# A change to a kernel

A Trainium2 kernel in raw Bass. Each change is traced through the code before it is run; then its result is given, and at the end why.

## The inputs

From the reference program:

~~~python
D_MODEL = 1024
BATCH = 1
SEQ = 256
DEPTH = 2
N_HEADS = 16
HEAD_DIM = D_MODEL // N_HEADS
ROPE_THETA = 10000.0
NORM_EPS = 1e-6
PLE_DIM = 256
N_MIXERS = 2
N_MOBA_LAYERS = (DEPTH + 1) // 2
N_NSA_LAYERS = DEPTH // 2
NEG_INF = -1e30
FORCE_SCORE = 1e30
MOBA_BLOCK = 256
MOBA_TOPK = 3
MOBA_Q_CHUNK = 16
MOBA_IN = 4 * D_MODEL
NSA_KV_GROUPS = 4
NSA_HEADS_PER_GROUP = N_HEADS // NSA_KV_GROUPS
NSA_KV_DIM = NSA_KV_GROUPS * HEAD_DIM
NSA_N_BRANCH = 3
CMP_LEN = 32
CMP_STRIDE = 16
CMP_HIDDEN = 4 * HEAD_DIM
SEL_BLOCK = 64
SEL_TOPN = 16
WINDOW = 512
NSA_Q_CHUNK = 64
NSA_IN = D_MODEL + 2 * NSA_N_BRANCH * NSA_KV_DIM + NSA_N_BRANCH * N_HEADS + D_MODEL
N_MEM = 256
RMS_EPS = 1e-6
MAX_POS_OFFSET = 1024
MASK_VALUE = -1e30
SSM_GROUPS = 32
SSM_GROUP_CH = 16
SSM_WIDTH = SSM_GROUPS * SSM_GROUP_CH
SSM_STATE = 64
MLA_HEADS = 8
MLA_Q_RANK = 512
MLA_KV_RANK = 256
MLA_NOPE = 64
MLA_ROPE = 32
MLA_V = 64
MLA_WIDTH = MLA_HEADS * MLA_V
Q_BLOCK = 128
HG_HEADS = 4
HG_DK = 128
def setup_inputs(seed=0):
    out = dict(first_inputs(seed))
    for name, value in second_inputs(seed + 1).items():
        if name != "x":
            out[name + "_2"] = value
    return out
def setup_inputs(seed=0):
    import zlib
    import numpy as np
    out = dict(_drawn_inputs(seed))
    spreads = {}
    factors = {'norm_gain': 8.0,
     'moba_q_gain': 8.0,
     'moba_k_gain': 8.0,
     'nsa_q_gain': 8.0,
     'nsa_k_gain': 8.0,
     'nsa_cmp_pe': 3.075,
     'ple_gate_gain': 64.0,
     'ssm_lam_re_2': 64.0,
     'ssm_lam_im_2': 32.344,
     'ssm_b_re_2': 44.424,
     'ssm_b_im_2': 44.496,
     'ssm_c_re_2': 45.224,
     'ssm_c_im_2': 45.072,
     'ssm_log_step_2': 33.856,
     'mla_q_norm_2': 8.0,
     'mla_kv_norm_2': 6.324,
     'hg_lb_2': 21.792,
     'hg_g_norm_2': 22.144,
     'norm_cross_2': 8.0,
     'norm_mem_2': 6.224,
     'ssm_d_2': 8.0,
     'ssm_w_glu_2': 8.0,
     'norm_ffn_2': 8.0,
     'ffn_w_gate_up_2': 3.691,
     'ffn_w_down_2': 3.707}
    for name, (base, spread) in spreads.items():
        noise = np.random.default_rng([zlib.crc32(name.encode()), seed]).standard_normal(out[name].shape)
        drawn = base * np.exp(spread * noise) if base else spread * noise
        out[name] = __import__('jax').numpy.asarray(drawn.astype(out[name].dtype))
    for name, factor in factors.items():
        out[name] = (out[name] * factor).astype(out[name].dtype)
    return out
~~~

## The kernel

This version passes the check below. Parts that the changes do not touch are left out, as marked.

~~~python
from contextlib import ExitStack
import numpy as np
import concourse.bass as bass
from concourse import mybir
from concourse.alu_op_type import AluOpType as ALU
F32 = mybir.dt.float32
F32R = mybir.dt.float32r
I32 = mybir.dt.int32
I8 = mybir.dt.int8
ACT = mybir.ActivationFunctionType
AX = mybir.AxisListType
P = 128
D = 1024
T = 256
TT = T // P
KD = D // P
# ... lines 17 to 19 left out
RING = 6
UNIT = 2048
BANKS = 8
# ... lines 23 to 25 left out
H, HD = 16, 64
KV = 4
NCMP = 15
NCP = 16
# ... lines 30 to 39 left out
V1 = dict(norm0=0, norm1=8, ple0=16, ple1=24, pe=32)
V2 = dict(mix=0, cross=8, mem=16, ffn=24, q=32, kv=36, lb0=38, lb1=42, hgn=46, skip=47,
# ... lines 42 to 49 left out
    def at(self, name, l):
        if not self.known:
            return 1
        value, in_layer = self.known["marks"][name]
        return value + l * self.layer if in_layer else value
# ... lines 55 to 57 left out
        self.lines, self.groups, self.evacs = {}, {}, {}
        self.in_layer = False
        self.bank_layer = known["bank_layer"] if known else [0] * BANKS
class Hand:
    def __init__(self, prog, name, bank_evac):
        self.p, self.line, self.bank_evac = prog, prog.lines[name], bank_evac
        self.l = 0
    def step(self, ins, mark=None):
        self.line.count += 1
        if mark is not None:
            self.line.mark(mark, self.p.in_layer)
    def last(self):
        return self.line.count + self.l * self.line.layer if self.p.in_layer else self.line.count
    def at(self, who, mark):
        return self.p.lines[who].at(mark, self.l)
    def bank(self, key):
        return self.p.groups[key][0]
    def evac_value(self, key):
        bank, value, in_layer = self.p.groups[key]
        return value + self.l * self.p.bank_layer[bank] if in_layer else value
    def evacuations(self, *keys):
        last = {}
        for key in keys:
            bank, value, _ = self.p.groups[key]
            if bank not in last or value > self.p.groups[last[bank]][1]:
                last[bank] = key
        return [(self.bank_evac[bank], self.evac_value(key)) for bank, key in last.items()]
    def evacuated(self, key, ins):
        self.p.evacs[key] = self.p.evacs.get(key, 0) + 1
def kview(w, k0, nk, c0, nc):
    return w[k0 * P:(k0 + nk) * P, c0:c0 + nc].rearrange("(k p) n -> p k n", p=P)
def weight_plan_first(A):
# ... lines 90 to 93 left out
    def ple(i):
# ... lines 95 to 154 left out
def slot_loads(plan, i):
    return sum(1 for j in range(i % RING, i + 1, RING) if plan[j] is not None)
# ... lines 157 to 170 left out
def build(nc, A, out, known, looped):
    plan1 = weight_plan_first(A)
    plan2 = [weight_plan_layer(A, l) for l in range(DEPTH)]
    prog = Program(known)
    with ExitStack() as ctx:
        def sb(name, shape, dt=F32):
            return ctx.enter_context(nc.sbuf_tensor(name, shape, dt))
        def sem(name):
            return ctx.enter_context(nc.semaphore(name))
        banks = [ctx.enter_context(nc.psum_tensor(f"bank{i}", [P, 512], F32)) for i in range(BANKS)]
        bank_evac = [sem(f"bank_evac{i}") for i in range(BANKS)]
        unit_ready = [sem(f"unit_ready{i}") for i in range(RING)]
# ... lines 183 to 186 left out
        pe_done = sem("pe_done")
        act_done = sem("act_done")
        dve_done = sem("dve_done")
        pool_done = sem("pool_done")
        for name in ("pe", "dve", "act", "pool", "sp"):
            prog.lines[name] = Line(known["lines"][name] if known else None)
        ring = sb("ring", [P, RING, UNIT])
        x = sb("x", [P, TT, D])
        xn = sb("xn", [P, TT, D])
        hT = sb("hT", [P, KD, T])
# ... lines 197 to 209 left out
        vt = sb("vt", [P, P])
# ... lines 211 to 231 left out
        arena = arena_scope.enter_context(nc.sbuf_tensor("arena", [P, ARENA], F32))
        top = {"at": 0, "most": 0}
        def take(*shape, at=None):
            n = int(np.prod(shape))
            a = top["at"] if at is None else at
            if at is None:
                top["at"] += n
            assert a + n <= ARENA, (a + n, ARENA)
            v = arena[:, a:a + n]
            if len(shape) == 2:
                v = v.rearrange("p (a b) -> p a b", a=shape[0])
            if len(shape) == 3:
                v = v.rearrange("p (a b c) -> p a b c", a=shape[0], b=shape[1])
            if len(shape) == 4:
                v = v.rearrange("p (a b c d) -> p a b c d", a=shape[0], b=shape[1], c=shape[2])
            return v
        qk = take(2, TT, H, HD)
# ... lines 249 to 257 stand in the diff
        gl_s = take(TT, H, 3)
# ... lines 259 to 271 stand in the diff
                  for i in range(2)]
        mem_in = zs.rearrange("p k t -> p (k t)").rearrange("p (t d) -> p t d", t=TT)
        top["most"] = top["at"]
        oT1 = qk[:, 0, :, :, :].rearrange("p t h d -> p (t h d)").rearrange("p (k t) -> p k t", k=KD)
# ... lines 276 to 278 left out
        top["at"] = 0
        gates = take(3 * KD, T)
# ... lines 281 to 343 left out
        nfin = hT[:, 0:4, :].rearrange("p k t -> p (k t)")
        m_tmp2 = hsq.rearrange("p t h d -> p (t h d)").rearrange("p (a b) -> p a b", a=2)
        top["most"] = max(top["most"], top["at"])
        arena_scope.close()
        def over_arena(name, at, shape):
            with ExitStack() as scope:
# ... lines 350 to 355 stand in the diff
        h_high = over_arena("h_high", 3 * KD * T + 4 * UNIT, [P, KD, T])
        h_low = over_arena("h_low", 3 * KD * T + 4 * UNIT + KD * T, [P, KD, T])
        at_f = 3 * KD * T + 4 * UNIT + 2 * KD * T
        f_tmp = arena[:, at_f:at_f + 4 * 512].rearrange("p (a b) -> p a b", a=4)
        gu_low = over_arena("gu_low", GU_LOW, [P, FF // P, T])
        assert at_f + 4 * 512 <= work + 2 * SB * (T + 1) + 64 and GU_LOW + FF // P * T <= ARENA
        ffn_first = [u is not None and u[0] == "fg" for u in plan2[0]].index(True)
# ... lines 363 to 375 left out
        def is_split(n):
            return ffn_first <= n < ffn_first + ffn_units
        prog.lines["sp"].layer_now = 0
        def in_layers(e, eng, body, before=lambda: None):
# ... lines 380 to 398 left out
        def _(pe):
# ... lines 400 to 402 left out
            unit_at = {"n": 0, "plan": plan1, "base": [0] * RING, "layer": [0] * RING}
            for s in range(RING):
                unit_at["layer"][s] = slot_loads(plan2[0], len(plan2[0]) - RING + s)
            def opened(key, evacs):
                b = turn[0] % BANKS
                turn[0] += 1
                if total[b] > 0 or prog.in_layer:
                    pe.wait_ge(bank_evac[b], total[b] + e.l * prog.bank_layer[b]
                               if prog.in_layer else total[b])
                total[b] += evacs
                prog.groups[key] = (b, total[b], prog.in_layer)
                assert key not in prog.evacs
                prog.evacs[("want", key)] = evacs
                return banks[b]
            def closed(key, ins):
                e.step(ins.then_inc(pe_done, 1), ("group", key))
            def unit(name):
# ... lines 420 to 425 left out
                pe.wait_ge(unit_ready[s], value + e.l * 16 * unit_at["layer"][s]
# ... lines 427 to 454 left out
            def norm_pe(n, src=x, evacs=2):
                pe.wait_ge(dve_done, e.at("dve", ("scales", n)))
                for j in range(KD // 2):
                    b = opened(("nT", n, j), evacs)
                    for i in range(2):
                        for tt in range(TT):
                            c = 2 * j + i
                            ins = pe.matmul(b[:, T * i + P * tt:T * i + P * (tt + 1)], src[:, tt, c * P:(c + 1) * P],
                                            scales[:, tt, :], start=True, stop=True)
                    closed(("nT", n, j), ins)
# ... lines 465 to 467 left out
            def units_fm(name, key, src, count):
                for i in range(count):
                    w = unit(name)
                    feature_major((key, i), w, src, 8, 0, 2)
                    unit_used()
            def units_tm(name, key, src, count):
                for i in range(count):
# ... lines 475 to 480 stand in the diff
                        scores(i)
                    if 0 <= i - lag < nh:
# ... lines 483 to 486 left out
            def causal_scores(key, q, k):
                b = opened(key, 1)
                pe.matmul(b[:, 0:P], q[:, 0:P], k[:, 0:P], start=True, stop=True)
                ins = pe.matmul(b[:, P:3 * P], q[:, P:T], k[:, 0:T], start=True, stop=True)
                closed(key, ins)
            def causal_moved(key, s):
                transposes(key, [(P * j, s[:, P * j:P * (j + 1)]) for j in range(3)])
# ... lines 494 to 505 stand in the diff
                pe.wait_ge(dve_done, e.at("dve", ("roped", "m", a)))
                src = qk[:, a, :, :, :].rearrange("p t h d -> p t (h d)")
# ... lines 508 to 540 left out
            units_tm("out", "mw", oT1, 4)
            def ple_pe(i):
                transposes(("pT", i), [(T * k + P * tt, p_in[:, i, tt, P * k:P * (k + 1)])
# ... lines 544 to 546 left out
                w = unit("proj")
                for c in range(2):
# ... lines 549 to 562 stand in the diff
                feature_major(("nz", i), unit("z"), hT, 8, 0, 2)
                unit_used()
            for s in range(2):
                pe.wait_ge(pool_done, e.at("pool", ("dup", s)))
                for j in range(2):
                    transposes(("cx", s, j), [(T * i + P * tt, dup[:, s, tt * KV + 2 * j + i, :, :].rearrange("p c d -> p (c d)"))
                                              for i in range(2) for tt in range(TT)], evacs=2)
# ... lines 570 to 649 left out
            def layer(l):
# ... lines 651 to 658 left out
                def gate(i):
# ... lines 660 to 876 left out
                for c in range(2 * n_down):
                    wh, wl = ffn_unit(c)
# ... lines 879 to 891 left out
                for i in range(n_down):
                    wh, wl = ffn_unit(2 * n_down + i)
# ... lines 894 to 912 left out
        def _(act):
            e = Hand(prog, "act", bank_evac)
            before = [None]
            def norm_squares(n, src, pieces=(((), (), (0, 1), 0, D),)):
                if before[0] is not None:
                    act.wait_ge(pe_done, e.at("pe", ("group", ("nT", before[0], KD // 2 - 1))))
# ... lines 919 to 934 left out
            def norm_evac_act(n, gain, dst=hT):
                for j in range(0, KD // 2, 2):
                    act.wait_ge(pe_done, e.at("pe", ("group", ("nT", n, j))))
                    b = banks[e.bank(("nT", n, j))]
                    for i in range(2):
                        k, src = 2 * j + i, b[:, T * i:T * (i + 1)]
                        if gain is None:
                            ins = act.activation(dst[:, k, :], src, ACT.Copy)
# ... lines 943 to 948 stand in the diff
                src = b[0:p, 0:cols] if src is None else src(b)
                if len(dst.shape) == 3 and len(src.shape) == 2:
                    src = src.rearrange("p (a b) -> p a b", a=dst.shape[1])
                if len(dst.shape) == 4 and len(src.shape) == 2:
                    src = src.rearrange("p (a b c) -> p a b c", a=dst.shape[1], b=dst.shape[2])
                e.evacuated(key, act.activation(dst, src, func).then_inc(bank_evac[e.bank(key)], 1))
# ... lines 955 to 960 left out
            def causal_exps(s, slot, c0):
                for tt, (a, b) in enumerate(((0, P), (P, 3 * P))):
                    ins = act.activation(s[:, a:b], s[:, a:b], ACT.Exp, bias=a_max[:, slot, c0 + tt:c0 + tt + 1],
                                         accum_out=a_sum[:, slot, c0 + tt:c0 + tt + 1])
                    yield ins
            act.wait_ge(first_ready, 16 * FIRST_LOADS)
# ... lines 967 to 973 stand in the diff
            e.step(act.activation(cos_t[:, :], tr_b[:, :], ACT.Sin, scale=0.5).then_inc(act_done, 1), "sines")
# ... lines 975 to 980 stand in the diff
                    norm_evac_act("mem", None, memn)
            act.wait_ge(dve_done, e.at("dve", ("hms", "m")))
# ... lines 983 to 994 left out
            def ple_act(i, key):
# ... lines 996 to 1012 stand in the diff
            for j in range(6):
                evac(("nk", j), kvr[:, j, :, :], 512)
                if j == 1:
                    head_root("nq", 32)
            evac(("ng", 0), gl_s[:, :, :, :], 96, ACT.Sigmoid)
            for j, n in enumerate(("ks", "kw")):
# ... lines 1019 to 1053 left out
            def layer(l):
# ... lines 1055 to 1059 left out
                e.step(act.activation(s5v[:, 0, :], vt[:, V2["step"]:V2["step"] + SB], ACT.Exp).then_inc(act_done, 1), "s_step")
# ... lines 1061 to 1066 left out
                e.step(act.activation(s5v[:, 7, :], s5v[:, 4, :], ACT.Sin, scale=0.5).then_inc(act_done, 1), "s_sines")
# ... lines 1068 to 1103 left out
                act.wait_ge(pe_done, e.at("pe", ("group", ("qlT", 0))))
                b = banks[e.bank(("qlT", 0))]
                for i in range(2):
                    e.evacuated(("qlT", 0), act.activation(qlT[:, i, :], b[:, T * i:T * (i + 1)], ACT.Copy,
                                                      scale=vt[:, V2["q"] + i:V2["q"] + i + 1]).then_inc(bank_evac[e.bank(("qlT", 0))], 1))
# ... lines 1109 to 1130 left out
                def between_levels(n):
                    name, j = BETWEEN_LEVELS[n]
                    if name != "mo2":
                        dst, func = (hv, ACT.Copy) if name == "hi" else (hg, ACT.Silu)
# ... lines 1135 to 1147 left out
                for j in range(2):
                    act.wait_ge(pe_done, e.at("pe", ("group", ("hoT", j))))
                    b = banks[e.bank(("hoT", j))]
                    e.evacuated(("hoT", j), act.activation(sT[:, 2 * j:2 * j + 2, :], b[:, :].rearrange("p (a b) -> p a b", a=2),
                                                      ACT.Copy, scale=vt[:, V2["hgn"]:V2["hgn"] + 1]).then_inc(bank_evac[e.bank(("hoT", j))], 1))
# ... lines 1153 to 1158 left out
                def x_exps(h):
# ... lines 1160 to 1162 left out
                    for tt in range(TT):
# ... lines 1164 to 1166 left out
                        if tt:
                            e.evacuated(("xs", h), ins.then_inc(bank_evac[e.bank(("xs", h))], 1))
# ... lines 1169 to 1171 left out
                def ffn_high(c):
                    act.wait_ge(unit_ready[(ffn_first + c) % RING], unit_loaded(ffn_first + c, e.l))
                    act.wait_ge(pe_done, e.at("pe", before_ffn(c)))
                    e.step(act.activation(w_high[:, c % 2, :], ring[:, (ffn_first + c) % RING, :], ACT.Copy).then_inc(act_done, 1), ("high", c))
# ... lines 1176 to 1188 stand in the diff
                    evac(("fg", i), f_tmp[:, i % 4, :], 512, ACT.Silu)
                    ffn_high(2 * i + 2)
# ... lines 1191 to 1193 left out
                    e.step(act.activation(gu_high[:, 2 * i:2 * i + 2, :].rearrange("p a b -> p (a b)"), f_tmp[:, i % 4, :],
                                          ACT.Copy).then_inc(act_done, 1), ("gu_high", i))
# ... lines 1196 to 1202 left out
        def _(dve):
            e = Hand(prog, "dve", bank_evac)
            tt_, ts_, stt_ = dve.tensor_tensor, dve.tensor_scalar, dve.scalar_tensor_tensor
            def norm_dve(n, parts=1):
# ... lines 1207 to 1213 left out
                e.step(dve.reciprocal(st_b[:, :], st_c[:, :]).then_inc(dve_done, 1))
                dve.wait_ge(dve_done, e.last())
# ... lines 1216 to 1221 stand in the diff
                    b = banks[e.bank(("nT", n, j))]
                    for i in range(2):
                        k, src = 2 * j + i, b[:, T * i:T * (i + 1)]
                        if gain is None:
                            ins = dve.tensor_copy(dst[:, k, :], src)
                        else:
                            ins = ts_(dst[:, k, :], src, vt[:, gain + k:gain + k + 1], None, ALU.mult)
                        e.evacuated(("nT", n, j), ins.then_inc(bank_evac[e.bank(("nT", n, j))], 1))
            def evac(key, dst, cols, p=P, src=None):
                dve.wait_ge(pe_done, e.at("pe", ("group", key)))
# ... lines 1232 to 1235 left out
                e.evacuated(key, dve.tensor_copy(dst, src).then_inc(bank_evac[e.bank(key)], 1))
            def reduce_angle(dst, kk, ang, mark):
# ... lines 1238 to 1241 left out
                e.step(stt_(dst, kk, -TWO_PI[0], ang, ALU.mult, ALU.add).then_inc(dve_done, 1))
                dve.wait_ge(dve_done, e.last())
                for part in TWO_PI[1:]:
                    e.step(stt_(dst, kk, -part, dst, ALU.mult, ALU.add).then_inc(dve_done, 1))
                    dve.wait_ge(dve_done, e.last())
                e.step(ts_(dst, dst, PI, -PI, ALU.min, ALU.max).then_inc(dve_done, 1), mark)
                dve.wait_ge(dve_done, e.last())
            def head_norm(n, v, p, count, gain_of, tmp_v):
# ... lines 1250 to 1259 left out
                for part, gain in gain_of:
                    e.step(tt_(part, part, bc(gains[0:p, gain, :], 1, [part.shape[1], HD]), ALU.mult).then_inc(dve_done, 1))
                dve.wait_ge(dve_done, e.last())
            def rope(v, c, s, half, t, mark):
# ... lines 1264 to 1271 left out
                e.step(tt_(x1, t[0], t[1], ALU.subtract).then_inc(dve_done, 1))
# ... lines 1273 to 1284 left out
            def causal_max(bank_key, s, slot, c0, scale):
                dve.wait_ge(pe_done, e.at("pe", ("group", bank_key)))
# ... lines 1287 to 1294 left out
            dve.wait_ge(pe_done, e.at("pe", ("group", "vt1")))
            b = banks[e.bank("vt1")]
            e.evacuated("vt1", dve.tensor_copy(vt[:, 0:64], b[:, 0:64]).then_inc(bank_evac[e.bank("vt1")], 1))
            for s_, v_ in e.evacuations("vt1"):
# ... lines 1299 to 1305 stand in the diff
            dve.wait_ge(dve_done, e.last())
            for tt in range(TT):
# ... lines 1308 to 1315 left out
            dve.wait_ge(dve_done, e.last())
            e.step(ts_(chm[:, 0, 0:1], chm[:, 0, 1:2], -1.0, 1.0, ALU.mult, ALU.add).then_inc(dve_done, 1))
# ... lines 1318 to 1325 stand in the diff
            e.step(ts_(cos_t[:, :], cos_t[:, :], -2.0, 1.0, ALU.mult, ALU.add).then_inc(dve_done, 1))
            dve.wait_ge(dve_done, e.last())
            for s_, v_ in e.evacuations(*[("mq", j) for j in range(4)], *[("mk", j) for j in range(4)]):
# ... lines 1329 to 1339 left out
            def m_scores(h):
                if h >= 3:
                    dve.wait_ge(pe_done, e.at("pe", ("group", ("mp", h - 3))))
# ... lines 1343 to 1346 left out
            def gated_out(key, h):
                if h % 2:
                    j = h // 2
                    dve.wait_ge(pe_done, e.at("pe", ("group", (key, j))))
                    b = banks[e.bank((key, j))]
                    e.evacuated((key, j), tt_(oT1[:, j, :], b[:, 0:T], zs[:, j, :], ALU.mult).then_inc(bank_evac[e.bank((key, j))], 1))
# ... lines 1353 to 1355 left out
            def add_x(key, j):
                dve.wait_ge(pe_done, e.at("pe", ("group", (key, j))))
                b = banks[e.bank((key, j))]
                xs = x[:, :, 256 * j:256 * (j + 1)]
                e.evacuated((key, j), tt_(xs, xs, b[:, :].rearrange("p (t c) -> p t c", t=TT), ALU.add).then_inc(bank_evac[e.bank((key, j))], 1))
            def ple_dve(i, key):
                for j in range(4):
                    add_x(key, j)
# ... lines 1364 to 1371 stand in the diff
                    dve.wait_ge(dve_done, e.last())
                    xs = x[:, :, 256 * j:256 * (j + 1)]
                    e.step(tt_(xs, xs, g_tmp[:, j], ALU.add).then_inc(dve_done, 1), ("x", i))
                    e.line.mark(("x", i, j), False)
# ... lines 1376 to 1382 stand in the diff
                dve.wait_ge(s_, v_)
            v = qkf[:, 0:32, :]
            head_norm("nq", v, P, 32, [(v, 2)], tmp_rows[:, 0:32, :])
            rope(qk[:, 0], cos1, sin1, 32, temps(P, TT, H, 32), ("roped", "n", 0))
            for n, kind, gain in (("ks", 2, 4), ("kw", 4, 5)):
                for s_, v_ in e.evacuations(("nk", kind)):
                    dve.wait_ge(s_, v_)
                v = kvr[:, kind]
                head_norm(n, v, P, 8, [(v, gain)], tmp_rows[:, 0:8, :])
                rope(v.rearrange("p (t g) d -> p t g d", t=TT), cos1, sin1, 32, temps(P, TT, KV, 32), ("roped", n))
            for s in range(2):
                for j in range(2):
                    dve.wait_ge(pe_done, e.at("pe", ("group", ("cx", s, j))))
# ... lines 1396 to 1399 left out
            for s in range(2):
                for s_, v_ in e.evacuations(("cx", s, 0), ("cx", s, 1)):
                    dve.wait_ge(s_, v_)
                for g in range(KV):
                    for a in range(2):
                        src = x2[:, s, g, 16 * a:16 * a + 240].rearrange("p (n j c) -> p j n c", n=NCMP, c=2)[:, :, :, 0]
                        c0 = V1["pe"] + 16 * s + 8 * a
                        e.step(tt_(flat_v[s][:, 8 * a:8 * a + 8, NCMP * g:NCMP * (g + 1)], src,
                                  bc(vt[:, c0:c0 + 8], 2, [8, NCMP]), ALU.add).then_inc(dve_done, 1), ("flat", s))
# ... lines 1409 to 1414 left out
            e.step(dve.tensor_copy(kcd[0:NCMP], bc(v, 2, [KV, 2, HD])).then_inc(dve_done, 1), "ckv")
            def n_scores(h):
                k = h % 3
                if h >= 3:
                    dve.wait_ge(pe_done, e.at("pe", ("group", ("np", h - 3, 2))))
                dve.wait_ge(pe_done, e.at("pe", ("group", ("ns", h, 0))))
# ... lines 1421 to 1442 left out
            def layer(l):
# ... lines 1444 to 1448 left out
                dve.wait_ge(pe_done, e.at("pe", ("group", "vt2")))
                b = banks[e.bank("vt2")]
                e.evacuated("vt2", dve.tensor_copy(vt[:, :], b[:, 0:P]).then_inc(bank_evac[e.bank("vt2")], 1))
# ... lines 1452 to 1638 left out
                for n, L in enumerate(LEVELS, 1):
# ... lines 1640 to 1645 left out
                    e.step(tt_(v[1][:, :, 0:L], ref, v[0][:, :, 0:L], ALU.subtract).then_inc(dve_done, 1), ("sub", L))
# ... lines 1647 to 1691 left out
                def x_scores(h):
                    k = h % 3
                    dve.wait_ge(pe_done, e.at("pe", ("group", ("xs", h))))
# ... lines 1695 to 1700 left out
                    dve.wait_ge(bank_evac[e.bank(("xs", h))], e.evac_value(("xs", h)) - 1)
# ... lines 1702 to 1707 left out
                def ffn_low(c):
                    dve.wait_ge(act_done, e.at("act", ("high", c)))
                    e.step(tt_(w_low[:, c % 2, :], ring[:, (ffn_first + c) % RING, :], w_high[:, c % 2, :].bitcast(F32),
                               ALU.subtract).then_inc(dve_done, 1), ("low", c))
                ffn_low(0)
                ffn_low(1)
                for u in range(2):
                    for tt in range(TT):
                        xs = x[:, tt, 512 * u:512 * (u + 1)]
                        dve.wait_ge(pe_done, e.at("pe", ("group", ("xw", u, tt))))
                        b = banks[e.bank(("xw", u, tt))]
                        e.evacuated(("xw", u, tt), tt_(xs, xs, b[:, :], ALU.add).then_inc(bank_evac[e.bank(("xw", u, tt))], 1))
# ... lines 1720 to 1732 stand in the diff
                        dve.wait_ge(s_, v_)
                    dve.wait_ge(pe_done, e.at("pe", ("group", ("fu", i))))
                    b = banks[e.bank(("fu", i))]
                    e.evacuated(("fu", i), tt_(f_tmp[:, i % 4, :], b[:, :], f_tmp[:, i % 4, :],
# ... lines 1737 to 1740 left out
                    e.step(tt_(gl, f_tmp[:, i % 4, :], gh.bitcast(F32), ALU.subtract).then_inc(dve_done, 1), ("gu", i))
                for c in range(2 * n_down + 2, ffn_units):
                    ffn_low(c)
                for tt in range(TT):
                    for c in range(2):
                        xs = x[:, tt, 512 * c:512 * (c + 1)]
                        dve.wait_ge(pe_done, e.at("pe", ("group", ("fd", tt, c))))
                        b = banks[e.bank(("fd", tt, c))]
                        e.evacuated(("fd", tt, c), tt_(xs, xs, b[:, :], ALU.add).then_inc(bank_evac[e.bank(("fd", tt, c))], 1))
                for s_, v_ in e.evacuations(*[("fd", tt, c) for tt in range(TT) for c in range(2)]):
                    dve.wait_ge(s_, v_)
            def product(key, u, j, branch):
                m, k = 4 * u + 2 * j, j % 2
                dve.wait_ge(pe_done, e.at("pe", ("group", (key, u, j))))
# ... lines 1755 to 1770 left out
        def _(pool):
# ... lines 1772 to 1792 left out
            e.step(pool.memset(kcT, 0.0).then_inc(pool_done, 1))
# ... lines 1794 to 1814 left out
            def scaled(out, src, col):
                return pool.tensor_tensor(out, src, col.to_broadcast([P, src.shape[1]]), ALU.mult)
# ... lines 1817 to 1825 stand in the diff
                e.step(pool.tensor_copy(dup[:, s], bc(kvr[:, s], 2, [TT * KV, 2, HD])).then_inc(pool_done, 1), ("dup", s))
            for a, n in enumerate(("ks", "kw")):
                pool.wait_ge(dve_done, e.at("dve", ("roped", n)))
                pool.wait_ge(pe_done, e.at("pe", ("group", ("cx", a, 1))))
                e.step(pool.tensor_copy(dup[:, a], bc(kvr[:, 2 + 2 * a], 2, [TT * KV, 2, HD])).then_inc(pool_done, 1), ("dup", 2 + a))
# ... lines 1831 to 1842 left out
            def layer(l):
# ... lines 1844 to 1852 left out
                while n < T:
# ... lines 1854 to 1860 left out
                    else:
# ... lines 1862 to 1864 left out
                        e.step(pool.tensor_tensor(c2, c2, tm, ALU.subtract).then_inc(pool_done, 1))
# ... lines 1866 to 1872 left out
                for blk in range(SB):
# ... lines 1874 to 1883 left out
                    e.step(pool.tensor_tensor(x_st[:, k, 0, :], x_tm[:, 0, :], x_tm[:, 1, :], ALU.subtract).then_inc(pool_done, 1))
# ... lines 1885 to 1895 left out
                pool.wait_ge(pe_done, e.at("pe", ("group", ("lo", 3))))
# ... lines 1897 to 1914 left out
                for k in range(KD):
                    e.step(scaled(memT[:, k, :], memn[:, k, :], vt[:, V2["mem"] + k:V2["mem"] + k + 1]).then_inc(pool_done, 1), "memT")
# ... lines 1917 to 1925 left out
        def _(sp):
            e = Hand(prog, "sp", bank_evac)
            def start(dst, src, **how):
                sp.dma_start(dst, src, **how).then_inc(start_ready, 16)
                loads.append(1)
            def first(dst, src):
                sp.dma_start(dst, src).then_inc(first_ready, 16)
                loads.append(1)
            def param(dst, src):
                sp.dma_start(dst, src).then_inc(params_ready, 16)
                loads.append(1)
            def row_view(v):
                return v.rearrange("(r c) -> r c", c=P)
            def load_unit(plan, n, before):
# ... lines 1940 to 1946 stand in the diff
                _, (nk, nc_), src = plan[n]
                s = n % RING
                sp.dma_start(ring[:, s, 0:nk * nc_].rearrange("p (k n) -> p k n", k=nk), src).then_inc(unit_ready[s], 16)
            loads = []
            first(x[:, :, :], A["x"][0].rearrange("(t p) d -> p t d", p=P))
            sp.wait_ge(pool_done, e.at("pool", "rows_clear"))
# ... lines 1953 to 1987 left out
            for n in range(RING, len(plan1)):
                if n == early:
                    sp.wait_ge(pe_done, e.at("pe", ("group", ("no", KD - 1))))
# ... lines 1991 to 1995 left out
            for l in range(DEPTH):
                for n in range(n_layer):
# ... lines 1998 to 2005 left out
                    if n == late and l + 1 < DEPTH:
                        e.l = l
                        for s_, v_ in e.evacuations(("fu", FF // 256 - 1)):
                            sp.wait_ge(s_, v_)
                        params(l + 1)
            e.l = DEPTH - 1
            sp.wait_ge(pe_done, e.at("pe", ("group", ("fu", FF // 256 - 1))))
            sp.dma_start(nfin, A["norm_final_2"].rearrange("(a d) -> a d", a=1).to_broadcast([P, D])).then_inc(out_stored, 16)
            sp.wait_ge(dve_done, e.at("dve", "final"))
            sp.dma_start(out.rearrange("a (t p) d -> p (a t) d", p=P), xn[:, :, :]).then_inc(out_stored, 16)
            sp.wait_ge(out_stored, 32)
# ... lines 2017 to 2030 left out
def kernel(**inputs):
# ... lines 2032 to 2035 left out
    for _ in range(2):
        nc = _bacc.Bacc("TRN2", target_bir_lowering=False, num_devices=1)
        A = {}
        for name in _INS:
            a = arrays[f"in_{name}_dram"]
            A[name] = nc.dram_tensor(f"in_{name}_dram", a.shape, mybir.dt.from_np(a.dtype), kind="ExternalInput").ap()
# ... lines 2042 to 2045 left out
~~~

## The check

Each version is built for the chip and then run in the instruction-level simulator with its race detector on. The run must end, and the outputs must be finite and agree with the reference within bounds. A version can fail by a data race, a semaphore race, a deadlock, NaN or inf, wrong values, a read of memory that it has not written, or a refusal by the build. The simulator fills memory that was never written with NaN and refuses most reads of bytes that still belong to an earlier tile.

## Change 1, to the kernel above

~~~diff
--- before.py
+++ after.py
@@ -249,9 +249,11 @@
         raw = qk[:, 1, :, :, :].rearrange("p t h d -> p (t h d)")
         vf = take(TT, H, HD)
         tmp = take(4, TT * H * HD // 2)
+        qT_at = top["at"]
         qT = take(KD, T)
         kT = take(KD, T)
         zs = take(KD, T)
+        sc_at = top["at"]
         sc = take(3, 832)
         pT = take(3, 1024)
         gains = take(6, HD)
@@ -259,13 +261,14 @@
         w2s = take(2, 2, HD)
         cmp_neg = take(TT, NCP)
         cmp_on = take(TT, NCP)
-        kvr = take(6, TT * KV, HD)
         kcT = take(KV, NCP)
         vcf = take(KV, HD)
+        p_in = take(2, TT, 256)
+        kvr_at = top["at"]
+        kvr = take(6, TT * KV, HD)
         kcf = take(KV, HD)
         hid = take(2, 2, 60)
         kcd = tmp[:, 3, 512:512 + KV * 2 * HD].rearrange("p (a b c) -> p a b c", a=KV, b=2)
-        p_in = take(2, TT, 256)
         dup = take(2, TT * KV, 2, HD)
         x2 = vf.rearrange("p t h d -> p (t h d)").rearrange("p (s g t) -> p s g t", s=2, g=KV)
         flat_v = [sc.rearrange("p a b -> p (a b)")[:, 960 * i:960 * (i + 1)].rearrange("p (j n) -> p j n", j=16)
@@ -350,6 +353,23 @@
                 if at:
                     scope.enter_context(nc.sbuf_tensor(f"{name}_starts", [P, at], F32))
                 return scope.enter_context(nc.sbuf_tensor(name, shape, F32R))
+        in_high = over_arena("in_high", qT_at, [P, KD, T])
+        in_low = over_arena("in_low", qT_at + KD * T, [P, KD, T])
+        q_high = over_arena("q_high", sc_at, [P, 2, UNIT])
+        gate_high = over_arena("gate_high", sc_at - UNIT, [P, 2, UNIT])
+        first_low = over_arena("first_low", kvr_at, [P, 2, UNIT])
+        first_split = [n for n, u in enumerate(plan1)
+                       if u is not None and (u[0] in ("q", "gate") or n < 8)]
+        def first_high(c):
+            return (gate_high if plan1[first_split[c]][0] == "gate" else q_high)[:, c % 2, :]
+        def first_group(c):
+            return ((("mq", "mk", ("pg", 0), "nq", ("pg", 1))[c // 4]), c % 4)
+        def before_first(c):
+            if c in (8, 9):
+                return "mw", 0
+            if c in (16, 17):
+                return "nw", 0
+            return first_group(11 if c == 12 else c - 2)
         gu_high = over_arena("gu_high", 0, [P, FF // P, T])
         w_high = over_arena("w_high", 3 * KD * T, [P, 2, UNIT])
         w_low = over_arena("w_low", 3 * KD * T + 2 * UNIT, [P, 2, UNIT])
@@ -475,6 +495,20 @@
                     w = unit(name)
                     token_major((key, i), w, src, 8, 0, w.shape[2], (0, 1))
                     unit_used()
+            def split_units(cs):
+                for c in cs:
+                    pe.wait_ge(dve_done, e.at("dve", ("first_low", c)))
+                    unit_at["n"] += 1
+                    wh, wl = (t.rearrange("p (k n) -> p k n", k=KD) for t in (first_high(c), first_low[:, c % 2, :]))
+                    key = first_group(c)
+                    b = opened(key, 1)
+                    for tt in range(TT):
+                        o, tok = b[:, 256 * tt:256 * (tt + 1)], slice(tt * P, (tt + 1) * P)
+                        for k in range(KD):
+                            pe.matmul(o, in_high[:, k, tok], wh[:, k, :], start=(k == 0), stop=False)
+                            pe.matmul(o, in_high[:, k, tok], wl[:, k, :], start=False, stop=False)
+                            ins = pe.matmul(o, in_low[:, k, tok], wh[:, k, :], start=False, stop=(k == KD - 1))
+                    closed(key, ins)
             def attention_pe(key, nh, scores, moved, values, lag=2):
                 for i in range(nh + lag + 1):
                     if i < nh:
@@ -494,12 +528,13 @@
             pe.wait_ge(first_ready, 16 * FIRST_LOADS)
             pe.wait_ge(pool_done, e.at("pool", "ident"))
             transposes("vt1", [(0, rows[0:64, :])])
-            norm_pe("n0")
+            norm_pe("n0", evacs=4)
             norm_ready("n0")
-            units_tm("q", "mq", hT, 4)
+            split_units(range(0, 4))
             pe.wait_ge(start_ready, 16 * START_LOADS)
             norm_pe("mem", mem_in)
-            units_tm("k", "mk", hT, 4)
+            split_units(range(4, 8))
+            pe.wait_ge(pool_done, e.at("pool", ("hT", "n0")))
             units_tm("v", "mv", hT, 4)
             units_fm("z", "mz", hT, 4)
             for a in range(2):
@@ -549,14 +584,15 @@
                     for tt in range(TT):
                         token_major(("pj", i, c, tt), w, pT_in, 2, 512 * c, 512, (tt,))
                 unit_used()
-                norm_pe(("pl", i))
+                norm_pe(("pl", i), evacs=4)
                 norm_ready(("pl", i))
-                units_tm("gate", ("pg", i), hT, 4)
+                split_units(range(8 + 8 * i, 12 + 8 * i))
             pT_in = pT.rearrange("p a b -> p (a b)")[:, 0:2 * T].rearrange("p (k t) -> p k t", k=2)
             ple_pe(0)
-            norm_pe("n1")
+            norm_pe("n1", evacs=4)
             norm_ready("n1")
-            units_tm("q", "nq", hT, 4)
+            split_units(range(12, 16))
+            pe.wait_ge(pool_done, e.at("pool", ("hT", "n1")))
             units_tm("kv", "nk", hT, 6)
             units_tm("gl", "ng", hT, 1)
             for i in range(2):
@@ -943,6 +979,22 @@
                         else:
                             ins = act.activation(dst[:, k, :], src, ACT.Copy, scale=vt[:, gain + k:gain + k + 1])
                         e.evacuated(("nT", n, j), ins.then_inc(bank_evac[e.bank(("nT", n, j))], 1))
+            def norm_high(n, gain, dst):
+                for j in range(KD // 2):
+                    act.wait_ge(pe_done, e.at("pe", ("group", ("nT", n, j))))
+                    b = banks[e.bank(("nT", n, j))]
+                    for k in range(2 * j, 2 * j + 2):
+                        ins = act.activation(dst[:, k, :], b[:, T * (k % 2):T * (k % 2 + 1)], ACT.Copy,
+                                             scale=vt[:, gain + k:gain + k + 1])
+                        e.evacuated(("nT", n, j), ins.then_inc(bank_evac[e.bank(("nT", n, j))], 1))
+            def split_high(c):
+                if c >= len(first_split):
+                    return
+                n = first_split[c]
+                act.wait_ge(unit_ready[n % RING], 16 * slot_loads(plan1, n))
+                if c >= 2:
+                    act.wait_ge(pe_done, e.at("pe", ("group", before_first(c))))
+                e.step(act.activation(first_high(c), ring[:, n % RING, :], ACT.Copy).then_inc(act_done, 1), ("first_high", c))
             def evac(key, dst, cols, func=ACT.Copy, p=P, src=None):
                 act.wait_ge(pe_done, e.at("pe", ("group", key)))
                 b = banks[e.bank(key)]
@@ -967,7 +1019,9 @@
             norm_act("n0", x)
             for s_, v_ in e.evacuations("vt1"):
                 act.wait_ge(s_, v_)
-            norm_evac_act("n0", V1["norm0"])
+            norm_high("n0", V1["norm0"], in_high)
+            split_high(0)
+            split_high(1)
             act.wait_ge(start_ready, 16 * START_LOADS)
             act.wait_ge(dve_done, e.at("dve", "reduced"))
             e.step(act.activation(sin_t[:, :], tr_b[:, :], ACT.Sin).then_inc(act_done, 1))
@@ -975,6 +1029,8 @@
             for a, name in ((0, "mq"), (1, "mk")):
                 for j in range(4):
                     evac((name, j), qk[:, a, :, 4 * j:4 * j + 4, :].rearrange("p t h d -> p t (h d)"), 512)
+                    if 4 * a + j + 2 < 8:
+                        split_high(4 * a + j + 2)
                     if name == "mq" and j == 2:
                         norm_act("mem", mem_in)
                 if name == "mq":
@@ -996,17 +1052,25 @@
                 norm_squares(("pl", i), x, [([(key, j)], (), (0, 1), 256 * j, 256) for j in range(4)])
                 evac(("pT", i), pT.rearrange("p a b -> p (a b)")[:, 0:512], 512)
                 norm_root(("pl", i))
+                split_high(8 + 8 * i)
+                split_high(9 + 8 * i)
                 for c in range(2):
                     for tt in range(TT):
                         evac(("pj", i, c, tt), prj[:, tt, 512 * c:512 * (c + 1)], 512)
-                norm_evac_act(("pl", i), V1[f"ple{i}"])
+                norm_high(("pl", i), V1[f"ple{i}"], in_high)
                 for j in range(4):
                     evac((("pg", i), j), g_tmp[:, j, :, :], 512, ACT.Sigmoid)
+                    if j < 2:
+                        split_high(8 + 8 * i + j + 2)
             ple_act(0, "mw")
+            split_high(12)
+            split_high(13)
             norm_act("n1", x, [((), [("x", 0, j)], (0, 1), 256 * j, 256) for j in range(4)])
-            norm_evac_act("n1", V1["norm1"])
+            norm_high("n1", V1["norm1"], in_high)
             for j in range(4):
                 evac(("nq", j), qk[:, 0, :, 4 * j:4 * j + 4, :].rearrange("p t h d -> p t (h d)"), 512)
+                if j < 2:
+                    split_high(12 + j + 2)
             def head_root(n, c):
                 act.wait_ge(dve_done, e.at("dve", ("hms", n)))
                 e.step(act.activation(hs_c[:, 0:c], hs_b[:, 0:c], ACT.Sqrt).then_inc(act_done, 1), ("hrt", n))
@@ -1176,13 +1240,7 @@
                 ffn_high(0)
                 ffn_high(1)
                 norm_act("n4", x, [([("xw", u, tt)], (), (tt,), 512 * u, 512) for u in range(2) for tt in range(TT)])
-                for j in range(KD // 2):
-                    act.wait_ge(pe_done, e.at("pe", ("group", ("nT", "n4", j))))
-                    b = banks[e.bank(("nT", "n4", j))]
-                    for k in range(2 * j, 2 * j + 2):
-                        ins = act.activation(h_high[:, k, :], b[:, T * (k % 2):T * (k % 2 + 1)], ACT.Copy,
-                                             scale=vt[:, V2["ffn"] + k:V2["ffn"] + k + 1])
-                        e.evacuated(("nT", "n4", j), ins.then_inc(bank_evac[e.bank(("nT", "n4", j))], 1))
+                norm_high("n4", V2["ffn"], h_high)
                 for i in range(n_down):
                     if i >= 4:
                         act.wait_ge(dve_done, e.at("dve", ("gu", i - 4)))
@@ -1216,6 +1274,18 @@
                 if n != "nf":
                     for tt in range(TT):
                         e.step(ts_(scales[:, tt, :], ident[:, :], st_b[:, tt:tt + 1], None, ALU.mult).then_inc(dve_done, 1), ("scales", n))
+            def norm_low(n, gain, high, low_):
+                for j in range(KD // 2):
+                    dve.wait_ge(bank_evac[e.bank(("nT", n, j))], e.evac_value(("nT", n, j)) - 2)
+                    b = banks[e.bank(("nT", n, j))]
+                    for k in range(2 * j, 2 * j + 2):
+                        ins = stt_(low_[:, k, :], b[:, T * (k % 2):T * (k % 2 + 1)], vt[:, gain + k:gain + k + 1],
+                                   high[:, k, :].bitcast(F32), ALU.mult, ALU.subtract)
+                        e.evacuated(("nT", n, j), ins.then_inc(bank_evac[e.bank(("nT", n, j))], 1))
+            def split_low(c):
+                dve.wait_ge(act_done, e.at("act", ("first_high", c)))
+                e.step(tt_(first_low[:, c % 2, :], ring[:, first_split[c] % RING, :], first_high(c).bitcast(F32),
+                           ALU.subtract).then_inc(dve_done, 1), ("first_low", c))
             def norm_evac_dve(n, gain, dst=hT):
                 for j in range(1, KD // 2, 2):
                     dve.wait_ge(pe_done, e.at("pe", ("group", ("nT", n, j))))
@@ -1299,7 +1369,9 @@
                 dve.wait_ge(s_, v_)
             dve.wait_ge(pool_done, e.at("pool", "ident"))
             norm_dve("n0")
-            norm_evac_dve("n0", V1["norm0"])
+            norm_low("n0", V1["norm0"], in_high, in_low)
+            split_low(0)
+            split_low(1)
             dve.wait_ge(start_ready, 16 * START_LOADS)
             dve.wait_ge(pool_done, e.at("pool", "constants"))
             e.step(dve.tensor_copy(pos_f[:, 0:5], pos_i[:, 0:5]).then_inc(dve_done, 1))
@@ -1318,8 +1390,12 @@
             dve.wait_ge(dve_done, e.last())
             e.step(ts_(chm[:, 1, :], chm[:, 0, :], -1.0, None, ALU.mult).then_inc(dve_done, 1))
             dve.wait_ge(dve_done, e.last())
+            for c in range(2, 5):
+                split_low(c)
             norm_dve("mem")
             norm_evac_dve("mem", None, memn)
+            for c in range(5, 8):
+                split_low(c)
             dve.wait_ge(act_done, e.at("act", "sines"))
             e.step(tt_(cos_t[:, :], cos_t[:, :], cos_t[:, :], ALU.mult).then_inc(dve_done, 1))
             dve.wait_ge(dve_done, e.last())
@@ -1364,8 +1440,12 @@
                 for s_, v_ in e.evacuations(*[(key, j) for j in range(4)]):
                     dve.wait_ge(s_, v_)
                 norm_dve(("pl", i), 4)
-                norm_evac_dve(("pl", i), V1[f"ple{i}"])
+                split_low(8 + 8 * i)
+                split_low(9 + 8 * i)
+                norm_low(("pl", i), V1[f"ple{i}"], in_high, in_low)
                 for j in range(4):
+                    if j < 2:
+                        split_low(8 + 8 * i + j + 2)
                     for s_, v_ in e.evacuations((("pg", i), j)):
                         dve.wait_ge(s_, v_)
                     e.step(tt_(g_tmp[:, j], g_tmp[:, j], prj[:, :, 256 * j:256 * (j + 1)], ALU.mult).then_inc(dve_done, 1))
@@ -1376,7 +1456,9 @@
                     dve.wait_ge(dve_done, e.last())
             ple_dve(0, "mw")
             norm_dve("n1", 4)
-            norm_evac_dve("n1", V1["norm1"])
+            norm_low("n1", V1["norm1"], in_high, in_low)
+            for c in range(12, 16):
+                split_low(c)
             cos1, sin1 = (t[:, 0:64].rearrange("p (t c) -> p t c", t=TT) for t in (cos_t, sin_t))
             tmp_rows = tmp.rearrange("p a b -> p (a b)").rearrange("p (n d) -> p n d", d=HD)
             for s_, v_ in e.evacuations(*[("nq", j) for j in range(4)]):
@@ -1720,13 +1802,7 @@
                 for s_, v_ in e.evacuations(*[("xw", u, tt) for u in range(2) for tt in range(TT)]):
                     dve.wait_ge(s_, v_)
                 norm_dve("n4", 2)
-                for j in range(KD // 2):
-                    dve.wait_ge(bank_evac[e.bank(("nT", "n4", j))], e.evac_value(("nT", "n4", j)) - 2)
-                    b = banks[e.bank(("nT", "n4", j))]
-                    for k in range(2 * j, 2 * j + 2):
-                        ins = stt_(h_low[:, k, :], b[:, T * (k % 2):T * (k % 2 + 1)], vt[:, V2["ffn"] + k:V2["ffn"] + k + 1],
-                                   h_high[:, k, :].bitcast(F32), ALU.mult, ALU.subtract)
-                        e.evacuated(("nT", "n4", j), ins.then_inc(bank_evac[e.bank(("nT", "n4", j))], 1))
+                norm_low("n4", V2["ffn"], h_high, h_low)
                 for i in range(n_down):
                     ffn_low(2 * i + 2)
                     for s_, v_ in e.evacuations(("fg", i)):
@@ -1817,9 +1893,16 @@
             def normalise(s, slot, c0, norm, mark):
                 for tt, (a, b) in enumerate(((0, P), (P, 3 * P))):
                     e.step(scaled(s[:, a:b], s[:, a:b], norm[:, slot, c0 + tt:c0 + tt + 1]).then_inc(pool_done, 1), mark)
+            def whole_input(n):
+                for s_, v_ in e.evacuations(*[("nT", n, j) for j in range(KD // 2)]):
+                    pool.wait_ge(s_, v_)
+                e.step(pool.tensor_tensor(hT[:, :, :], in_high[:, :, :].bitcast(F32), in_low[:, :, :].bitcast(F32),
+                                          ALU.add).then_inc(pool_done, 1), ("hT", n))
+            whole_input("n0")
             for h in range(H):
                 pool.wait_ge(dve_done, e.at("dve", ("ma", "rec", h)))
                 normalise(sc[:, h % 3, 0:384], h % 3, 0, a_rec, ("ma", "norm", h))
+            whole_input("n1")
             for s in range(2):
                 for s_, v_ in e.evacuations(("nk", s)):
                     pool.wait_ge(s_, v_)
@@ -1940,7 +2023,9 @@
                 if plan[n] is None:
                     return
                 if before is not None:
-                    if before[0] == "unit" and not before[1] and is_split(before[2]):
+                    if before[0] == "unit" and before[1] and before[2] in first_split:
+                        sp.wait_ge(dve_done, e.at("dve", ("first_low", first_split.index(before[2]))))
+                    elif before[0] == "unit" and not before[1] and is_split(before[2]):
                         sp.wait_ge(dve_done, e.at("dve", ("low", before[2] - ffn_first)))
                     else:
                         sp.wait_ge(pe_done, e.at("pe", before))
~~~

### Trace

1. Hunks in order.
- Arena: `qT_at`, `sc_at`, `kvr_at` recorded; `kcT`, `vcf`, `p_in` moved below `kvr`.
- Views `in_high`, `in_low`, `q_high`, `gate_high`, `first_low`; helpers `first_split`, `first_high`, `first_group`, `before_first`.
- PE: `split_units`; `norm_pe(..., evacs=4)` for n0, pl, n1; waits on pool `("hT", ...)`.
- ACT: `norm_high`, `split_high` and their calls; n4 uses `norm_high`.
- DVE: `norm_low`, `split_low` and their calls; n4 uses `norm_low`.
- Pool: `whole_input` writes `hT`.
- SP: slot reuse waits on `("first_low", ...)`.

2. Arena offsets in fp32 words. `qk` 0..4096, `vf` ..6144, `tmp` ..10240, so `qT_at` = 10240. `qT` ..12288, `kT` ..14336, `zs` ..16384 = `sc_at`. `sc` ..18880, `pT` ..21952, `gains` ..22336, `gl_s` ..22432, `w2s` ..22688, two masks ..22752, `kcT` ..22816, `vcf` ..23072, `p_in` ..24096 = `kvr_at`. `kvr` ..27168, `kcf` ..27424, `hid` ..27664, `dup` ..29712. The views are `in_high` = `qT`, `in_low` = `kT`, `q_high` 16384..20480, `gate_high` 14336..18432, `first_low` 24096..28192. All stay inside the old arena extent. The early-written `kcT` (memset by Pool) and `p_in` now lie below `first_low`, so neither is overwritten.

3. Does `q_high` hit `mem_in` (`zs`)? It starts at 16384, where `zs` ends. Does `gate_high` hit `pT_in`, which the projections read while chunk 9 is converted? It ends at 18432 and `pT` starts at 18880. Both are disjoint.

4. Chunk numbering. Units 0..7 give c = 0..7 (`mq`, `mk`), then gate 0 gives 8..11, q 12..15, gate 1 16..19. `first_group` gives c//4 = 2 -> `("pg",0)`, 3 -> `"nq"`, 4 -> `("pg",1)`, matching `split_units(range(8 + 8*i, 12 + 8*i))` and `range(12, 16)`. The keys match the `evac` calls, one increment each against `opened(key, 1)`. The plan's own lines are left out, but the PE call order agrees.

5. Reuse of the halves. c=2 waits for group 0, c=5 for group 3, c=7 for group 5. c=12 uses `q_high` slot 0, 16384..18432, which is the bytes of `gate_high` slot 1 (c = 9, 11). Does c-2 = 10 suffice? `before_first(12)` returns `first_group(11)`, which covers it; c=13 gives 11 through c-2. c=14 and 15 wait for 12 and 13. c=8, 9 wait for `("mw", 0)`: by then PE has consumed all of `oT1`, whose producer read `zs`, and the score transposes from `sc` precede it. c=16, 17 wait for `("nw", 0)` likewise for the second mixer. `first_low` inherits these waits, since `split_low` waits for `first_high`, which was issued after them.

6. Units. `split_units` advances `unit_at["n"]` and has no `unit_used`, so the PE unit marks vanish. Unit 6 (slot 0) then waits through the SP branch for `("first_low", 0)`; unit 27, if q starts at 25, waits for low of c=8. DVE low reads the ring after ACT high did, so both readers are finished. ACT waits `16 * slot_loads(plan1, n)`: for n=0, 16; for n=6, 32. The next load cannot start before low, so only the right increment meets the wait.

7. Startup deadlock test. ACT: high 0, 1, sines, evac mq0, high 2, evac mq1, high 3, evac mq2, high 4, norm mem, evac mq3, high 5, mem evacuation, mk0, high 6, mk1, high 7. DVE: low 0, 1, angles, low 2, 3, 4, norm mem, low 5, 6, 7. PE mq2 needs low 2, whose high 2 waits for mq0. High 4 waits for mq2, and DVE reaches low 4 without needing ACT's norm mem. Norm mem on ACT then meets DVE past low 4. High 5 needs mq3, which needs low 3. Low 5 comes after the mem evacuation, and mk1 needs it. Mk0 needs low 4. Low 6 follows high 6, which waits for mk0. No cycle. `"reduced"` is marked in left-out lines in the angle code before the new low 2 loop; by the printed `reduce_angle` calls' place, ACT does not wait for anything behind low 2.

8. PLE order. High 8, 9 precede the projection evacuations; DVE low 8, 9 need only them. High 10 follows evac pg0 (PE needed low 8), and DVE low 10 stands before its wait for pg0's evacuation, which is already progressing independently. High 11 follows evac pg1 and low 11 comes at j=1. Pg2 needs low 10, pg3 low 11. For n1, DVE low 12..15 run in sequence; high 14 follows nq0's evacuation, which needs low 12. This finishes.

9. Bank counts. `opened` adds 4; ACT gives two per bank, then DVE two. `norm_low` waits for `evac_value - 2`. Only ACT can have made those increments, as DVE makes its own after the wait. So DVE reads the bank and `in_high` after both ACT operations; the Trainium skill's PSUM page makes simultaneous reads by two engines on one bank and quadrant a collision, and this wait excludes it. `mem` keeps evacs=2 with the old pair of functions.

10. PSUM accumulation. One bank, two halves of 256 columns. The PSUM page says a first matmul clears bits, not data, over the bank; tt=0 ends its 24 matmuls before tt=1 starts, so nothing is lost. Shapes: lhsT `[P,128]`, rhs `[P,256]`, both F32R. `in_high`, `wh`, `wl` and `in_low` are written under F32R views by ACT or DVE, as low and high parts. The three products leave out only low times low.

11. `hT`. Does a reader of `hT` run before Pool? PE waits for `("hT","n0")` before `v` and for `("hT","n1")` before `kv`. Pool waits for every nT bank at its full value, so both halves are complete. Could `qT` or `kT` be overwritten while Pool reads? Their next writers evacuate transposes issued after PE's wait on Pool. PLE needs no `hT`. Before n1, the old readers of `hT` (`v`, `z`) are finished on PE before the nT n1 groups. Pool operands are SBUF, F32 through bitcast, so legal.

12. The first NSA write to `first_low` bytes is `kvr` by ACT from `nk`, after all nq groups on PE. `sc` and `pT` are written after `cx` or score groups, later still. In the layers, ACT and DVE start after the pg1 gate groups they evacuate or consumed; Pool's first layer waits are left out, as are the places of `prj` and `g_tmp`. The printed lines show no conflict there.

13. Forecast: the riskiest new access is `q_high` slot 0 for c=12 over `gate_high` slot 1, closed by `first_group(11 if c == 12 else c - 2)`. The remaining doubt sits in unprinted aliases and early memsets. Every traced hazard has a wait, so a pass is expected.

Verdict before the run: it passes the check (chance of passing: 77 in 100).

### Result

The version passed the check.

## Why change 1 passed

A near version failed with a data race:

~~~text
RaceCondition: Single-core race (core 0)
WRITE(first_low) without proper synchronization with prior op WRITE(arena) which is Pool instruction #65, but this WRITE is only synchronized with Pool instructions through #8.
Prior Instruction I-9913 :  PL Memset out=[dt.float32@arena_set+26912:[[30050, 128], [1, 256]]] mode=Const constant=0  update:S[pool_done]++1
Current Instruction I-7418 : DVE TensorTensor wait:S[act_done]>=5 out=[dt.float32r@first_low_set+2048:[[4096, 128], [1, 2048]]] in=[dt.float32@ring_set+2048:[[12288, 128], [1, 2048]], dt.float32@q_high_set+2048:[[4096, 128], [1, 2048]]] op=AluOpType.subtract  update:S[dve_done]++1
~~~

From that version to this one:

~~~diff
--- before.py
+++ after.py
@@ -263,8 +263,8 @@
         cmp_on = take(TT, NCP)
         kcT = take(KV, NCP)
+        vcf = take(KV, HD)
         p_in = take(2, TT, 256)
         kvr_at = top["at"]
         kvr = take(6, TT * KV, HD)
-        vcf = take(KV, HD)
         kcf = take(KV, HD)
         hid = take(2, 2, 60)
~~~

`first_low` is laid over the arena, and DVE fills it at the very start: `split_low(0)` and `split_low(1)` come right after `norm_low("n0", ...)`. `split_low` waits only for `act_done`, so Pool's memsets later than its instruction #8 are not ordered with it. The layout has to protect them.

Here `vcf = take(KV, HD)` stands before `kvr_at`. Counted in words, `kcT` is 22752..22816, `vcf` 22816..23072, `p_in` 23072..24096, and `first_low` 24096..28192. The zeroed `vcf` lies below it.

The near version took `vcf` after `kvr`. Then `p_in` ended at 23840, which became `kvr_at`. `kvr` ended at 26912, and `vcf` was 26912..27168. Slot 1 of `first_low` was 25888..27936 and covered it. The message names exactly this: a Pool Memset of `[1, 256]` at `arena_set+26912`, I-9913, Pool instruction #65, against I-7418, which writes `first_low_set+2048`. DVE was synchronized with Pool only through #8.

The rule comes from the message: two writes to the same bytes need an order. The memset's own line is left out, but its offset and size identify `vcf`. The passing run shows no further race in the simulator; a chip was not run.

The trace in hindsight. Step 2 decided it: its offsets are right and put `vcf` at 22816..23072. But it credits only "The early-written `kcT` (memset by Pool) and `p_in`". `vcf` is memset early too, and it was the operand at risk. Step 13 ranks `q_high` slot 0 for c=12 as riskiest; the near run points to `first_low` over `vcf`.

Step 7 is false in "by the printed `reduce_angle` calls' place": only the definition is printed, no call. The place of the `"reduced"` mark was a guess, and the run ended, which settles it for the simulator.

Step 12 left Pool's first layer waits and the places of `prj` and `g_tmp` open; step 13 left early memsets open. The pass settles these for the simulator.

To carry over. When a new buffer is laid over an arena and written early behind a wait on one engine only, list every early memset by another engine and compute its word range against the new buffer; ranges that overlap need an order.
